# A change to a kernel

A Trainium2 kernel in raw Bass. Each change is traced through the code before it is run; then its result is given, and at the end why.

## The inputs

From the reference program:

~~~python
D_MODEL = 1024
BATCH = 1
SEQ = 256
DEPTH = 2
D_MIX = D_MODEL
DIFF_WIDTH = D_MIX // 2
DSA_WIDTH = D_MIX - DIFF_WIDTH
DIFF_HEADS = 4
DIFF_V_DIM = DIFF_WIDTH // DIFF_HEADS
DIFF_QK_DIM = DIFF_V_DIM // 2
DSA_HEADS = 4
DSA_HEAD_DIM = DSA_WIDTH // DSA_HEADS
IDX_HEADS = 8
IDX_DIM = 64
INDEX_TOPK = 256
ROPE_THETA = 500000.0
ROPE_FRACTION = 4
Q_BLOCK = 128
NORM_EPS = 1e-6
SUBLN_EPS = 1e-5
LN_EPS = 1e-6
SPLIT_SIZES = (
    DIFF_WIDTH, DIFF_WIDTH, DIFF_WIDTH, DIFF_WIDTH,
    DSA_WIDTH, DSA_WIDTH, DSA_WIDTH, DSA_WIDTH,
    IDX_HEADS * IDX_DIM, IDX_DIM, IDX_HEADS,
)
N_IN = sum(SPLIT_SIZES)
SPLIT_OFFSETS = [int(o) for o in np.cumsum(SPLIT_SIZES)[:-1]]
kernel_name = 'hybrid_diffattn_dsa_parallel_heads'
_drawn_inputs = setup_inputs
def setup_inputs(seed: int = 0) -> dict:
    key = jax.random.key(seed)
    ks = jax.random.split(key, 14)
    nrm = jax.random.normal
    f32 = jnp.float32
    return {
        'x': nrm(ks[0], (BATCH, SEQ, D_MODEL), f32),
        'positions': jnp.arange(SEQ, dtype=jnp.int32),
        'pre_norm_w': 1.0 + 0.02 * nrm(ks[1], (DEPTH, D_MODEL), f32),
        'post_norm_w': 1.0 + 0.02 * nrm(ks[2], (DEPTH, D_MODEL), f32),
        'w_in': nrm(ks[3], (DEPTH, D_MODEL, N_IN), f32) * D_MODEL ** -0.5,
        'w_out': nrm(ks[4], (DEPTH, D_MIX, D_MODEL), f32) * D_MIX ** -0.5,
        'lambda_q1': 0.1 * nrm(ks[5], (DEPTH, DIFF_QK_DIM), f32),
        'lambda_k1': 0.1 * nrm(ks[6], (DEPTH, DIFF_QK_DIM), f32),
        'lambda_q2': 0.1 * nrm(ks[7], (DEPTH, DIFF_QK_DIM), f32),
        'lambda_k2': 0.1 * nrm(ks[8], (DEPTH, DIFF_QK_DIM), f32),
        'diff_subln_w': 1.0 + 0.02 * nrm(ks[9], (DEPTH, DIFF_V_DIM), f32),
        'idx_k_norm_w': 1.0 + 0.02 * nrm(ks[10], (DEPTH, IDX_DIM), f32),
        'idx_k_norm_b': 0.02 * nrm(ks[11], (DEPTH, IDX_DIM), f32),
    }
def setup_inputs(seed=0):
    import zlib
    import numpy as np
    out = dict(_drawn_inputs(seed))
    spreads = {}
    factors = {}
    for name, (base, spread) in spreads.items():
        noise = np.random.default_rng([zlib.crc32(name.encode()), seed]).standard_normal(out[name].shape)
        drawn = base * np.exp(spread * noise) if base else spread * noise
        out[name] = __import__('jax').numpy.asarray(drawn.astype(out[name].dtype))
    for name, factor in factors.items():
        out[name] = (out[name] * factor).astype(out[name].dtype)
    return out
~~~

## The kernel

This version passes the check below. Parts that the changes do not touch are left out, as marked.

~~~python
from contextlib import ExitStack
import numpy as np
import concourse.bass as bass
from concourse import mybir
F32 = mybir.dt.float32
F32R = mybir.dt.float32r
BF16 = mybir.dt.bfloat16
I32 = mybir.dt.int32
ALU = mybir.AluOpType
ACT = mybir.ActivationFunctionType
AX = mybir.AxisListType
P = 128
DEPTH = 2
SEQ = 256
D_MODEL = 1024
WIDTH = 512
HEADS = 4
E = WIDTH // HEADS
DIFF_QK = E // 2
IDX_HEADS = 8
IDX_DIM = WIDTH // IDX_HEADS
# ... lines 22 to 26 left out
BLOCKS = SEQ // P
KT = D_MODEL // P
HALF = KT // 2
# ... lines 30 to 32 left out
DG, SG, IQ, TAIL, DQ, DK, SQ, SK, DV, SV = range(10)
COLUMNS = [(3, WIDTH), (7, WIDTH), (8, WIDTH), (9, IDX_DIM + IDX_HEADS), (0, WIDTH), (1, WIDTH),
           (4, WIDTH), (5, WIDTH), (2, WIDTH), (6, WIDTH)]
CHUNKS = len(COLUMNS)
IN_UNITS = 2 * CHUNKS
UNITS = IN_UNITS + 4
GROUPS = BLOCKS * CHUNKS
RING = 4
assert UNITS % RING == 0
REST = [(c, b) for c in range(2, CHUNKS) for b in range(BLOCKS)]
def order(layer):
    return ([(0, 0), (0, 1), (1, 0), (1, 1)] if layer == 0 else [(0, 0), (1, 0), (0, 1), (1, 1)]) + REST
def place(layer, chunk, b):
    return order(layer).index((chunk, b))
# ... lines 47 to 49 left out
ROW = dict(lq1=DIFF_QK, lk1=DIFF_QK, lq2=DIFF_QK, lk2=DIFF_QK, subln=E, ik_w=IDX_DIM, ik_b=IDX_DIM,
           post=D_MODEL, lam_init=1, one_minus=1)
AT = {}
for _name, _n in ROW.items():
# ... lines 54 to 60 stand in the diff
class Count:
    def __init__(self, sem, per_layer, before=0):
        self.sem, self.per_layer, self.before = sem, per_layer, before
    def at(self, layer, n):
        return layer * self.per_layer + (self.before + n)
def build_trunk(nc, x, positions, freqs, pre_t, rows, w_in, w_out, out):
    ctx = ExitStack()
    with ctx:
# ... lines 69 to 74 left out
        def count(name, per_layer, before=0):
            return Count(sem(name), per_layer, before)
        raw = sb("w_raw", [P, RING, HALF, WIDTH])
        w_hi = sb("w_hi", [P, RING, HALF, WIDTH], F32R)
        w_lo = sb("w_lo", [P, RING, HALF, WIDTH], F32R)
        h_hi = sb("h_hi", [P, KT, SEQ], F32R)
        h_lo = sb("h_lo", [P, KT, SEQ], F32R)
        m_hi = sb("m_hi", [P, HALF, SEQ], F32R)
        m_lo = sb("m_lo", [P, HALF, SEQ], F32R)
        xres = sb("xres", [P, BLOCKS, D_MODEL])
        gate = sb("gate", [P, BLOCKS, 2, WIDTH])
        nat = sb("nat", [P, 2, BLOCKS, WIDTH])
        v_diff = sb("v_diff", [P, BLOCKS, WIDTH])
        v_dsa = sb("v_dsa", [P, BLOCKS, WIDTH])
# ... lines 89 to 96 left out
        pbuf = sb("pbuf", [P, 4, WIDTH])
        pT = sb("pT", [P, 3, WIDTH])
# ... lines 99 to 116 left out
        ms_x, rx, ms_y, ry = st[:, 8:10], st[:, 10:12], st[:, 12:14], st[:, 14:16]
        ms_o, ro = st[:, 16:24], st[:, 24:32]
        ep = st[:, 32:48]
# ... lines 120 to 125 left out
        A = [pb("bank_a0", [P, WIDTH]), pb("bank_a1", [P, WIDTH])]
        S = [pb("bank_s0", [P, WIDTH]), pb("bank_s1", [P, WIDTH])]
        T = [pb("bank_t0", [P, WIDTH]), pb("bank_t1", [P, WIDTH])]
        O = [pb("bank_o0", [P, WIDTH]), pb("bank_o1", [P, WIDTH])]
        raw_landed = [count(f"raw_landed{i}", 16 * (UNITS // RING)) for i in range(RING)]
        hi_done = count("hi_done", UNITS)
# ... lines 132 to 135 left out
        out_unit_used = count("out_unit_used", 3, 1)
        proj_done = count("proj_done", GROUPS)
        proj_moved = count("proj_moved", GROUPS)
        y_done = count("y_done", 2, 1)
        y_read = count("y_read", 2, 2)
        x_landed = [sem(f"x_landed{b}") for b in range(BLOCKS)]
# ... lines 142 to 148 stand in the diff
        s_filled = count("s_filled", S_USES)
        s_freed = count("s_freed", S_USES)
        s_maxed = count("s_maxed", S_USES - S_DIFF0)
        idx_used = count("idx_used", S_DIFF0)
        o_filled = count("o_filled", 4)
        o_squared = count("o_squared", 2)
        x_squared = count("x_squared", 2)
        y_squared = count("y_squared", 2)
        mean_ready = count("mean_ready", 2)
        rx_ready = count("rx_ready", 2)
        ry_ready = count("ry_ready", 2)
        ro_ready = count("ro_ready", 2)
        ik_var = count("ik_var", 1)
        ik_rstd = count("ik_rstd", 1)
        ik_ready = count("ik_ready", 1)
        h_hi_done = count("h_hi_done", 4)
        h_lo_done = count("h_lo_done", 4)
# ... lines 166 to 181 left out
        def unit(ring, u):
            return ring[:, u % RING, :, 0:chunk_width(u)]
        def lo_of(u):
            return (lo_done_pool, u // RING + 1) if u % RING == 3 else (lo_done_dve, 3 * (u // RING) + u % RING + 1)
        def weights(layer, u):
            if u < IN_UNITS:
                part, width = COLUMNS[u // 2]
                k0, c0, w = u % 2 * HALF * P, part * WIDTH, w_in
            else:
                width = WIDTH
                k0, c0, w = (u - IN_UNITS) // 2 * HALF * P, (u - IN_UNITS) % 2 * WIDTH, w_out
            return w[layer, k0:k0 + HALF * P, c0:c0 + width].rearrange("(k p) n -> p k n", p=P)
        def param(name):
# ... lines 195 to 200 stand in the diff
        def _(sp):
            sp.dma_start(xres[:, 0, :], x[0, 0:P, :]).then_inc(x_landed[0], 16)
            sp.dma_start(raw[:, 0, 0:2, :], weights(0, 0)[:, 0:2, :]).then_inc(first_piece[0], 16)
            sp.dma_start(raw[:, 0, 2:HALF, :], weights(0, 0)[:, 2:HALF, :]).then_inc(raw_landed[0].sem, 16)
            sp.dma_start(xres[:, 1, :], x[0, P:SEQ, :]).then_inc(x_landed[1], 16)
            for u in range(1, RING):
                sp.dma_start(unit(raw, u), weights(0, u)).then_inc(raw_landed[u].sem, 16)
            sp.dma_start(prm[:, :], rows[0:1, :].to_broadcast([P, ROW_N])).then_inc(prm_landed.sem, 16)
            for layer in range(DEPTH):
                for u in range(UNITS - RING):
                    done, n = lo_of(u)
                    sp.wait_ge(done.sem, done.at(layer, n))
                    sp.dma_start(unit(raw, u + RING), weights(layer, u + RING)).then_inc(raw_landed[u % RING].sem, 16)
                if layer < DEPTH - 1:
                    for u in range(RING):
                        done, n = lo_of(UNITS - RING + u)
                        sp.wait_ge(done.sem, done.at(layer, n))
                        sp.dma_start(unit(raw, u), weights(layer + 1, u)).then_inc(raw_landed[u].sem, 16)
# ... lines 219 to 232 stand in the diff
                        mm = pe.transpose(T[n][:, k * P:(k + 1) * P], xres[:, b, at:at + P], ident[:, :])
                    mm.then_inc(t_filled.sem, 1)
            def body(layer):
                def bank_t(j):
                    pe.wait_ge(t_drained.sem, t_drained.at(layer, j - 1))
                    return T[j % 2]
                def bank_s(j):
                    if j < 2:
                        pe.wait_ge(y_read.sem, y_read.at(layer, 0))
                    else:
                        pe.wait_ge(s_freed.sem, s_freed.at(layer, j - 1))
                    return S[j % 2]
                def turn(j, parts):
                    bank = bank_t(j)
                    for n, part in enumerate(parts):
                        mm = pe.transpose(bank[:, n * P:(n + 1) * P], part, ident[:, :])
                    mm.then_inc(t_filled.sem, 1)
                def turn_nat(j, slot, rope):
# ... lines 251 to 292 stand in the diff
                        rows_h = slice(IDX_DIM * (h % 2), IDX_DIM * (h % 2 + 1))
                        mm = pe.matmul(bank[:, i * n:(i + 1) * n], iqT[rows_h, h // 2, b * P:(b + 1) * P],
                                       ikT[rows_h, 0:n], start=True, stop=True)
                    mm.then_inc(s_filled.sem, 1)
                def mask_bank(bank, masks, b):
                    n = P * (b + 1)
                    for i, m in enumerate(masks):
                        pe.matmul(bank[:, :].rearrange("p (r k) -> p r k", k=n), ident_b[:, :],
                                  m[:, None, :].to_broadcast([P, WIDTH // n, n]), start=(i == 0), stop=False)
                def diff_scores(j, b, heads):
                    bank, n, m = bank_s(j), P * (b + 1), j % 2
                    mask_bank(bank, [causal_b[:, P:SEQ] if b == 0 else causal_b[:, :]], b)
                    for i, h in enumerate(heads):
                        rows_m = slice(DIFF_QK * m, DIFF_QK * (m + 1))
                        mm = pe.matmul(bank[:, i * n:(i + 1) * n], dqT[rows_m, h, b * P:(b + 1) * P],
                                       dkT[rows_m, h, 0:n], start=False, stop=(i == len(heads) - 1))
                    mm.then_inc(s_filled.sem, 1)
                def dsa_scores(j, b, heads):
                    bank, n = bank_s(j), P * (b + 1)
                    pe.wait_ge(chosen_ready.sem, chosen_ready.at(layer, b + 1))
                    mask_bank(bank, [chosen[b][:, :]] + ([causal_b[:, P:SEQ]] if b == 0 else []), b)
                    for i, h in enumerate(heads):
                        mm = pe.matmul(bank[:, i * n:(i + 1) * n], sqT[:, h, b * P:(b + 1) * P],
                                       skT[:, h, 0:n], start=False, stop=(i == len(heads) - 1))
                    mm.then_inc(s_filled.sem, 1)
                def turn_probs(j, use, b, heads):
                    n = P * (b + 1)
                    turn(j, [pbuf[:, use % 4, i * n + t * P:i * n + (t + 1) * P] for i in range(heads) for t in range(b + 1)])
                def values(o, b, v, tiles, drained, moved):
                    pe.wait_ge(t_drained.sem, t_drained.at(layer, drained))
                    pe.wait_ge(proj_moved.sem, proj_moved.at(layer, moved))
                    pe.wait_ge(mixn_ready.sem, mixn_ready.at(layer, o - 1))
                    for h, parts in enumerate(tiles):
                        for t, part in enumerate(parts):
                            mm = pe.matmul(O[o % 2][:, h * E:(h + 1) * E], part, v[:, t, h * E:(h + 1) * E],
                                           start=(t == 0), stop=(t == len(parts) - 1))
                    mm.then_inc(o_filled.sem, 1)
                def slot(i, n):
                    return pT[:, i, n * P:(n + 1) * P]
                def turn_mix(j, i, o):
# ... lines 333 to 350 stand in the diff
                    second(1)
# ... lines 352 to 359 stand in the diff
                    second(g)
                turn_nat(T_IQ, 0, 1)
                first(9)
                pe.wait_ge(ik_ready.sem, ik_ready.at(layer, 1))
                turn(T_IK, [ik2[:, b, :, :].rearrange("p t d -> p (t d)") for b in range(BLOCKS)])
                second(9)
                first(10)
                pe.wait_ge(t_drained.sem, t_drained.at(layer, T_IK + 1))
# ... lines 368 to 381 left out
                pe.wait_ge(t_drained.sem, t_drained.at(layer, T_DK + 2))
                diff_scores(6, 0, range(HEADS))
                diff_scores(7, 0, range(HEADS))
                second(13)
                first(14)
                diff_scores(8, 1, (0, 1))
# ... lines 388 to 396 stand in the diff
                pe.wait_ge(combined.sem, combined.at(layer, 2))
                turn_probs(T_PD1A, 8, 1, 2)
# ... lines 399 to 407 stand in the diff
                second(17)
                first(18)
                dsa_scores(13, 1, (0, 1))
                dsa_scores(14, 1, (2, 3))
                values(1, 1, v_diff, [[slot(1 + h // 2, 2 * (h % 2) + t) for t in range(2)] for h in range(HEADS)],
                       T_PD1B + 1, place(layer, DV, 1) + 1)
                second(18)
                turn_mix(T_MD0, 0, 0)
                first(19)
                pe.wait_ge(s_freed.sem, s_freed.at(layer, 13))
# ... lines 418 to 434 stand in the diff
                pe.wait_ge(t_drained.sem, t_drained.at(layer, T_MD1 + 1))
                out_part(0, 1, 0).then_inc(out_unit_used.sem, 1)
                turn_mix(T_MS1, 1, 3)
                out_part(0, 1, 1).then_inc(out_unit_used.sem, 1)
                pe.wait_ge(t_drained.sem, t_drained.at(layer, T_MS1 + 1))
                out_part(1, 1, 0).then_inc(out_unit_used.sem, 1)
                if layer < DEPTH - 1:
                    turn_x(layer + 1, 0)
                out_part(1, 1, 1).then_inc(y_done.sem, 1)
# ... lines 444 to 448 left out
        def _(act):
            def split_hi(layer, u):
                if u >= RING:
                    v = u - RING
                    if v % 2 == 0:
                        act.wait_ge(first_half_used.sem, first_half_used.at(layer, v // 2 + 1))
                    else:
                        act.wait_ge(proj_done.sem, proj_done.at(layer, place(layer, v // 2, 1) + 1))
                act.wait_ge(raw_landed[u % RING].sem, raw_landed[u % RING].at(layer, 16 * (u // RING + 1)))
                act.activation(unit(w_hi, u), unit(raw, u), ACT.Copy).then_inc(hi_done.sem, 1)
            def x_hi(layer, b):
                for n in range(2):
                    j = 2 * b + n
                    act.wait_ge(t_drained.sem, t_drained.at(layer, j + 1))
# ... lines 463 to 469 stand in the diff
                def move(g):
                    chunk, b = order(layer)[g]
                    width = COLUMNS[chunk][1]
                    dst = {DG: gate[:, b, 0, :], SG: gate[:, b, 1, :], TAIL: ikn[:, b, :], DV: v_diff[:, b, :],
                           SV: v_dsa[:, b, :], IQ: nat[:, 0, b, :], DQ: nat[:, 1, b, :], DK: nat[:, 0, b, :],
                           SQ: nat[:, 1, b, :], SK: nat[:, 0, b, :]}[chunk]
                    act.wait_ge(proj_done.sem, proj_done.at(layer, g + 1))
# ... lines 477 to 480 left out
                def relu(j):
# ... lines 482 to 484 left out
                    act.activation(pbuf[:, j % 4, :], S[j % 2][:, :], ACT.Relu).then_inc(s_freed.sem, 1)
                def exps(j, b, n_rows):
# ... lines 487 to 490 left out
                    for i in range(n_rows):
                        ins = act.activation(pbuf[:, j % 4, i * n:(i + 1) * n], S[j % 2][:, i * n:(i + 1) * n], ACT.Exp,
                                             bias=neg_max[:, r + i:r + i + 1], accum_out=sums[:, r + i:r + i + 1])
                    ins.then_inc(s_freed.sem, 1)
                def square_o(b):
                    act.wait_ge(o_filled.sem, o_filled.at(layer, b + 1))
                    for h in range(HEADS):
                        ins = act.activation(mixn[:, b, h * E:(h + 1) * E], O[b][:, h * E:(h + 1) * E], ACT.Square,
# ... lines 499 to 508 stand in the diff
                if layer:
                    square_x(layer, 1)
                move(0)
                if layer:
                    x_hi(layer, 1)
                move(1)
                split_hi(layer, 4)
# ... lines 516 to 518 left out
                if layer:
                    split_hi(layer, 5)
                split_hi(layer, 6)
                move(3)
                split_hi(layer, 7)
                for g in range(5, 10):
# ... lines 525 to 533 stand in the diff
                split_hi(layer, 14)
                relu(4)
                relu(5)
                move(11)
# ... lines 538 to 564 left out
                split_hi(layer, 22)
                move(19)
                split_hi(layer, 23)
                square_y(0)
                if layer < DEPTH - 1:
                    act.wait_ge(out_unit_used.sem, out_unit_used.at(layer, 1))
# ... lines 571 to 580 stand in the diff
            act.dma_start(frq[:, :], freqs.to_broadcast([P, NF])).then_inc(small_landed, 16)
            act.wait_ge(first_piece[0], 16)
            act.activation(w_hi[:, 0, 0:2, :], raw[:, 0, 0:2, :], ACT.Copy).then_inc(first_piece[1], 1)
            x_hi(0, 0)
            act.wait_ge(raw_landed[0].sem, 16)
            act.activation(w_hi[:, 0, 2:HALF, :], raw[:, 0, 2:HALF, :], ACT.Copy).then_inc(hi_done.sem, 1)
# ... lines 587 to 596 left out
        def _(dve):
            steps = [0]
            def split_lo(layer, u):
                dve.wait_ge(hi_done.sem, hi_done.at(layer, u + 1))
                dve.tensor_tensor(unit(w_lo, u), unit(raw, u), unit(w_hi, u).bitcast(F32), ALU.subtract).then_inc(lo_done_dve.sem, 1)
            def drain_x(layer, b):
                for n in range(2):
# ... lines 604 to 610 stand in the diff
                for n in range(2):
                    j = 2 * b + n
                    dve.wait_ge(h_hi_done.sem, h_hi_done.at(layer, j + 1))
                    part = (slice(None), slice(HALF * n, HALF * (n + 1)), slice(b * P, (b + 1) * P))
                    dve.tensor_tensor(h_lo[part], pT[:, j % 3, :].rearrange("p (k t) -> p k t", k=HALF),
                                      h_hi[part].bitcast(F32), ALU.subtract).then_inc(h_lo_done.sem, 1)
            def body(layer):
                steps[0] = 0
                def mark(ins):
                    steps[0] += 1
                    ins.then_inc(dve_chain.sem, 1)
# ... lines 622 to 626 left out
                def drain(j, dst, scale=None):
                    dve.wait_ge(t_filled.sem, t_filled.at(layer, j + 1))
                    if scale is None:
                        ins = dve.tensor_copy(dst, T[j % 2][:, 0:dst.free_size()])
                    else:
                        ins = dve.tensor_scalar(dst, T[j % 2][:, :], scale, None, ALU.mult)
                    ins.then_inc(t_drained.sem, 1)
                def drain_pair(j, dst, scale=None):
                    for n in range(2):
                        drain(j + n, dst[:, 2 * n:2 * n + 2, :].rearrange("p f t -> p (f t)"), scale)
                def drain_mix(j, dst_hi, dst_lo, b):
                    dve.wait_ge(t_filled.sem, t_filled.at(layer, j + 1))
                    part = (slice(None), slice(0, HALF), slice(b * P, (b + 1) * P))
                    src = T[j % 2][:, :].rearrange("p (k t) -> p k t", k=HALF)
                    link(dve.tensor_copy(dst_hi[part], src))
                    dve.tensor_tensor(dst_lo[part], src, dst_hi[part].bitcast(F32), ALU.subtract).then_inc(t_drained.sem, 1)
                def index_key():
                    dve.wait_ge(proj_moved.sem, proj_moved.at(layer, place(layer, TAIL, 1) + 1))
# ... lines 645 to 689 left out
                def chosen_mask(b):
                    dve.tensor_scalar(chosen[b][:, :], work[b][:, :], TAKEN_ABOVE, NEG, ALU.is_gt, ALU.mult).then_inc(chosen_ready.sem, 1)
                def row_max(j, b, n_rows):
                    dve.wait_ge(s_filled.sem, s_filled.at(layer, j + 1))
                    r = 4 * (j % 4)
                    dve.tensor_reduce(neg_max[:, r:r + n_rows], S[j % 2][:, :].rearrange("p (r k) -> p r k", r=n_rows),
                                      AX.X, ALU.max, negate=True).then_inc(s_maxed.sem, 1)
                def combine(j, b, n_heads):
                    n, r = P * (b + 1), 4 * (j % 4)
                    dve.wait_ge(s_freed.sem, s_freed.at(layer, j + 2))
                    for at in (r, r + 4):
                        mark(dve.reciprocal(inv[:, at:at + n_heads], sums[:, at:at + n_heads]))
                    settle()
                    link(dve.tensor_scalar(inv[:, r + 4:r + 4 + n_heads], inv[:, r + 4:r + 4 + n_heads], neg_lam, None, ALU.mult))
                    for i in range(n_heads):
                        p1 = pbuf[:, j % 4 + 1, i * n:(i + 1) * n]
                        mark(dve.tensor_scalar(p1, p1, inv[:, r + 4 + i:r + 5 + i], None, ALU.mult))
                    settle()
                    for i in range(n_heads):
                        p0 = pbuf[:, j % 4, i * n:(i + 1) * n]
                        p1 = pbuf[:, j % 4 + 1, i * n:(i + 1) * n]
                        ins = dve.scalar_tensor_tensor(out=p0, in0=p0, scalar=inv[:, r + i:r + i + 1], in1=p1, op0=ALU.mult, op1=ALU.add)
                        if i < n_heads - 1:
                            mark(ins)
                    ins.then_inc(combined.sem, 1)
                def gated(o, scalars):
                    b, mixer = o % 2, o // 2
                    for h in range(HEADS):
                        part = slice(h * E, (h + 1) * E)
                        ins = dve.scalar_tensor_tensor(out=mixn[:, b, part], in0=O[b][:, part], scalar=scalars[h],
                                                       in1=gate[:, b, mixer, part], op0=ALU.mult, op1=ALU.mult)
                    ins.then_inc(mixn_ready.sem, 1)
                def gate_diff(b):
# ... lines 723 to 725 left out
                    gated(b, [ro[:, HEADS * b + h:HEADS * b + h + 1] for h in range(HEADS)])
                def gate_dsa(b):
                    for use in ((12,), (13, 14))[b]:
                        r, n = 4 * (use % 4), 4 if b == 0 else 2
                        mark(dve.reciprocal(inv[:, r:r + n], sums[:, r:r + n]))
# ... lines 731 to 745 stand in the diff
                dve.wait_ge(prm_landed.sem, prm_landed.at(layer, 16))
                lam_a, lam_b = pbuf[:, 0, 0:DIFF_QK], pbuf[:, 0, DIFF_QK:2 * DIFF_QK]
                mark(dve.tensor_tensor_reduce(lam_a, param("lq1"), param("lk1"), 1.0, 0.0, ALU.mult, ALU.add, lam_s[:, 0:1]))
                dve.tensor_tensor_reduce(lam_b, param("lq2"), param("lk2"), 1.0, 0.0, ALU.mult, ALU.add, lam_s[:, 1:2]).then_inc(lam_summed.sem, 1)
                split_lo(layer, 5)
                split_lo(layer, 6)
# ... lines 752 to 756 left out
                split_lo(layer, 12)
                drain(T_IK, ikT[:, :])
                split_lo(layer, 13)
                index_sum(0, 0, (0, 2, 4, 6))
                index_sum(1, 0, (1, 3, 5, 7))
# ... lines 762 to 770 stand in the diff
                choose(1, 3)
                row_max(6, 0, 4)
                row_max(7, 0, 4)
                split_lo(layer, 16)
                dve.wait_ge(lam_exped.sem, lam_exped.at(layer, 1))
                link(dve.tensor_tensor(neg_lam, lam_e[:, 1:2], lam_e[:, 0:1], ALU.subtract))
                link(dve.tensor_tensor(neg_lam, neg_lam, param("lam_init"), ALU.subtract))
                combine(6, 0, HEADS)
                row_max(8, 1, 2)
# ... lines 780 to 799 stand in the diff
                row_max(14, 1, 2)
                drain_mix(T_MD0, m_hi, m_lo, 0)
                gate_diff(1)
# ... lines 803 to 820 stand in the diff
            dve.nop().then_inc(y_done.sem, y_done.before)
            dve.nop().then_inc(y_read.sem, y_read.before)
# ... lines 823 to 837 stand in the diff
            for layer in range(DEPTH):
                body(layer)
        @block.gpsimd
        def _(pool):
            steps, setup = [0], [0]
            def root_x(layer, b):
                pool.wait_ge(x_squared.sem, x_squared.at(layer, b + 1))
                mean = ep[:, 4 + b:5 + b]
                pool.tensor_scalar(mean, ms_x[:, b:b + 1], 1.0 / D_MODEL, NORM_EPS, ALU.mult, ALU.add).then_inc(mean_ready.sem, 1)
                pool.wait_ge(mean_ready.sem, mean_ready.at(layer, b + 1))
                pool.tensor_tensor(rx[:, b:b + 1], mean, neg_half[:, 0:1], ALU.pow).then_inc(rx_ready.sem, 1)
            def settle_setup(ins):
                setup[0] += 1
                ins.then_inc(pool_setup, 1)
# ... lines 852 to 862 left out
            def rotary_angles():
                turn_parts = (6.28125, 0.0019350051879882812, 3.019916e-07)
                pi, magic = 3.1415925, 1.5 * 2.0 ** 23
                ang, whole, arg, product = trig[:, 0, :], trig[:, 1, :], trig[:, 2:4, :], trig[:, 6, :]
# ... lines 867 to 880 left out
            def body(layer):
# ... lines 882 to 889 left out
                def split_lo(u):
                    pool.wait_ge(hi_done.sem, hi_done.at(layer, u + 1))
                    pool.tensor_tensor(unit(w_lo, u), unit(raw, u), unit(w_hi, u).bitcast(F32), ALU.subtract).then_inc(lo_done_pool.sem, 1)
                def rope(chunk, heads, half, table):
# ... lines 894 to 904 left out
                    pool.tensor_tensor(v[:, :, 0:2 * half], c, s, ALU.add).then_inc(rope_done.sem, 1)
# ... lines 906 to 912 left out
                for b in range(BLOCKS):
                    pool.wait_ge(proj_moved.sem, proj_moved.at(layer, place(layer, DG, b) + 1))
                    g = gate[:, b, 0, :].rearrange("p (h e) -> p h e", h=HEADS)
                    pool.tensor_tensor(g, g, subln[:, None, :].to_broadcast([P, HEADS, E]), ALU.mult).then_inc(gate_ready.sem, 1)
                for g in range(4, GROUPS + 1):
# ... lines 918 to 931 left out
                    if g == 16:
                        rope(SK, HEADS, HS, 2)
                    if g in (18, 19):
                        b = g - 18
                        pool.wait_ge(o_squared.sem, o_squared.at(layer, b + 1))
                        part = slice(HEADS * b, HEADS * (b + 1))
                        inverse_root(ro[:, part], ms_o[:, part], ep[:, 8 + 4 * b:12 + 4 * b], 1.0 / E, SUBLN_EPS, ro_ready)
                    if (g + 3) % RING == 3:
                        split_lo(g + 3)
                for b in range(BLOCKS):
                    pool.wait_ge(y_squared.sem, y_squared.at(layer, b + 1))
                    link(pool.tensor_tensor(ms_y[:, b:b + 1], ep[:, 2 * b:2 * b + 1], ep[:, 2 * b + 1:2 * b + 2], ALU.add))
                    inverse_root(ry[:, b:b + 1], ms_y[:, b:b + 1], ep[:, 6 + b:7 + b], 1.0 / D_MODEL, NORM_EPS, ry_ready)
                    if b == 0 and layer < DEPTH - 1:
                        root_x(layer + 1, 0)
                assert steps[0] == POOL_STEPS, steps[0]
            settle_setup(pool.memset(ident[:, :], 0.0))
# ... lines 949 to 987 left out
~~~

## The check

Each version is built for the chip and then run in the instruction-level simulator with its race detector on. The run must end, and the outputs must be finite and agree with the reference within bounds. A version can fail by a data race, a semaphore race, a deadlock, NaN or inf, wrong values, a read of memory that it has not written, or a refusal by the build. The simulator fills memory that was never written with NaN and refuses most reads of bytes that still belong to an earlier tile.

## Change 1, to the kernel above

~~~diff
--- before.py
+++ after.py
@@ -54,7 +54,7 @@
     AT[_name] = (sum(ROW[x] for x in AT), sum(ROW[x] for x in AT) + _n)
 ROW_N = sum(ROW.values())
 T_IQ, T_IK, T_DQ, T_DK, T_SQ, T_PD0, T_PD1A = 4, 6, 7, 9, 11, 13, 14
-T_SK, T_PD1B, T_MD0, T_PS0, T_MD1, T_MS0, T_PS1, T_MS1 = 15, 17, 18, 19, 20, 21, 22, 24
+T_SK, T_PD1B, T_MD0, T_PS0, T_MD1, T_PS1A, T_PS1B, T_MS0, T_MS1 = 15, 17, 18, 19, 20, 21, 22, 23, 24
 T_USES = 25
 S_IDX, S_DIFF0, S_DIFF1, S_DSA0, S_DSA1 = 0, 6, 8, 12, 13
 S_USES = 15
@@ -142,7 +142,7 @@
         small_landed = sem("small_landed")
         pre_landed = sem("pre_landed")
         prm_landed = count("prm_landed", 16)
-        x_ready = count("x_ready", BLOCKS)
+        x_ready = count("x_ready", 2 * BLOCKS)
         out_landed = sem("out_landed")
         t_filled = count("t_filled", T_USES)
         t_drained = count("t_drained", T_USES, 1)
@@ -195,6 +195,7 @@
             a, b = AT[name]
             return prm[:, a:b]
         subln = param("subln")
+        y_w = pbuf[:, :, :].rearrange("p (b a) n -> p b (a n)", b=BLOCKS)
         ik_tmp = pbuf[:, 1, 0:2 * BLOCKS * 2 * HD].rearrange("p (t b d) -> p t b d", t=2, b=BLOCKS)
         block = ctx.enter_context(nc.Block())
         @block.sync
@@ -219,14 +220,16 @@
                     sp.wait_ge(y_read.sem, y_read.at(layer, 2))
                     sp.dma_start(prm[:, :], rows[layer + 1:layer + 2, :].to_broadcast([P, ROW_N])).then_inc(prm_landed.sem, 16)
             for b in range(BLOCKS):
-                sp.wait_ge(x_ready.sem, x_ready.at(DEPTH, b + 1))
-                sp.dma_start(out[0, b * P:(b + 1) * P, :], xres[:, b, :]).then_inc(out_landed, 16)
-            sp.wait_ge(out_landed, 16 * BLOCKS)
+                for n in range(2):
+                    part = slice(n * WIDTH, (n + 1) * WIDTH)
+                    sp.wait_ge(x_ready.sem, x_ready.at(DEPTH, 2 * b + n + 1))
+                    sp.dma_start(out[0, b * P:(b + 1) * P, part], xres[:, b, part]).then_inc(out_landed, 16)
+            sp.wait_ge(out_landed, 16 * 2 * BLOCKS)
         @block.tensor
         def _(pe):
             def turn_x(layer, b):
-                pe.wait_ge(x_ready.sem, x_ready.at(layer, b + 1))
                 for n in range(2):
+                    pe.wait_ge(x_ready.sem, x_ready.at(layer, 2 * b + n + 1))
                     pe.wait_ge(t_drained.sem, t_drained.at(layer, max(2 * b + n - 1, 0)))
                     for k in range(HALF):
                         at = (HALF * n + k) * P
@@ -251,42 +254,34 @@
                     pe.wait_ge(rope_done.sem, rope_done.at(layer, rope))
                     for n in range(2):
                         turn(j + n, [nat[:, slot, b, f * P:(f + 1) * P] for f in (2 * n, 2 * n + 1) for b in range(BLOCKS)])
-                def product(bank, xs, b, k, ring_slot, kk, width, start, stop):
-                    tok = slice(b * P, (b + 1) * P)
-                    x_hi, x_lo = xs
-                    whi = w_hi[:, ring_slot, kk, 0:width]
-                    wlo = w_lo[:, ring_slot, kk, 0:width]
-                    pe.matmul(bank[:, 0:width], x_hi[:, k, tok], whi, start=start, stop=False)
-                    pe.matmul(bank[:, 0:width], x_hi[:, k, tok], wlo, start=False, stop=False)
-                    return pe.matmul(bank[:, 0:width], x_lo[:, k, tok], whi, start=False, stop=stop)
+                def part_of(g, half):
+                    chunk, b = order(layer)[g]
+                    u, width, tok = 2 * chunk + half, COLUMNS[chunk][1], slice(b * P, (b + 1) * P)
+                    bank = A[g % 2][:, 0:width]
+                    whi, wlo = unit(w_hi, u), unit(w_lo, u)
+                    pe.wait_ge(hi_done.sem, hi_done.at(layer, u + 1))
+                    pe.wait_ge(h_hi_done.sem, h_hi_done.at(layer, 2 * b + half + 1))
+                    for kk in range(HALF):
+                        pe.matmul(bank, h_hi[:, HALF * half + kk, tok], whi[:, kk, :], start=half == 0 and kk == 0, stop=False)
+                    pe.wait_ge(h_lo_done.sem, h_lo_done.at(layer, 2 * b + half + 1))
+                    for kk in range(HALF):
+                        pe.matmul(bank, h_lo[:, HALF * half + kk, tok], whi[:, kk, :], start=False, stop=False)
+                    done, n = lo_of(u)
+                    pe.wait_ge(done.sem, done.at(layer, n))
+                    for kk in range(HALF):
+                        mm = pe.matmul(bank, h_hi[:, HALF * half + kk, tok], wlo[:, kk, :], start=False,
+                                       stop=half == 1 and kk == HALF - 1)
+                    return mm
                 def first(g):
-                    chunk, b = order(layer)[g]
                     if g < 2:
                         pe.wait_ge(y_read.sem, y_read.at(layer, -1))
                     else:
                         pe.wait_ge(proj_moved.sem, proj_moved.at(layer, g - 1))
-                    if b == 0:
-                        done, n = lo_of(2 * chunk)
-                        pe.wait_ge(done.sem, done.at(layer, n))
-                    if g == place(layer, 0, b):
-                        pe.wait_ge(h_hi_done.sem, h_hi_done.at(layer, 2 * b + 1))
-                        pe.wait_ge(h_lo_done.sem, h_lo_done.at(layer, 2 * b + 1))
-                    for kk in range(HALF):
-                        mm = product(A[g % 2], (h_hi, h_lo), b, kk, 2 * chunk % RING, kk, COLUMNS[chunk][1], kk == 0, False)
-                    if b == 1:
+                    mm = part_of(g, 0)
+                    if order(layer)[g][1] == 1:
                         mm.then_inc(first_half_used.sem, 1)
                 def second(g):
-                    chunk, b = order(layer)[g]
-                    if b == 0:
-                        done, n = lo_of(2 * chunk + 1)
-                        pe.wait_ge(done.sem, done.at(layer, n))
-                    if g == place(layer, 0, b):
-                        pe.wait_ge(h_hi_done.sem, h_hi_done.at(layer, 2 * b + 2))
-                        pe.wait_ge(h_lo_done.sem, h_lo_done.at(layer, 2 * b + 2))
-                    for kk in range(HALF):
-                        mm = product(A[g % 2], (h_hi, h_lo), b, HALF + kk, (2 * chunk + 1) % RING, kk, COLUMNS[chunk][1],
-                                     False, kk == HALF - 1)
-                    mm.then_inc(proj_done.sem, 1)
+                    part_of(g, 1).then_inc(proj_done.sem, 1)
                 def index_logits(j, b, heads):
                     bank, n = bank_s(j), P * (b + 1)
                     for i, h in enumerate(heads):
@@ -333,18 +328,19 @@
                     pe.wait_ge(mixn_ready.sem, mixn_ready.at(layer, o + 1))
                     turn(j, [mixn[:, i, k * P:(k + 1) * P] for k in range(HALF)])
                 def out_part(half, b, n):
-                    xs = (m_hi, m_lo) if half == 0 else (h_hi, h_lo)
-                    u = IN_UNITS + 2 * half + n
-                    if b == 0:
-                        done, at = lo_of(u)
-                        pe.wait_ge(done.sem, done.at(layer, at))
-                    for kk in range(HALF):
-                        mm = product((A, S)[b][n], xs, b, kk, u % RING, kk, WIDTH, half == 0 and kk == 0,
-                                     half == 1 and kk == HALF - 1)
+                    x_hi, x_lo = (m_hi, m_lo) if half == 0 else (h_hi, h_lo)
+                    u, tok = IN_UNITS + 2 * half + n, slice(b * P, (b + 1) * P)
+                    bank = (A, S)[b][n][:, :]
+                    done, at = lo_of(u)
+                    pe.wait_ge(done.sem, done.at(layer, at))
+                    for i, (x, w) in enumerate(((x_hi, w_hi), (x_lo, w_hi), (x_hi, w_lo))):
+                        for kk in range(HALF):
+                            mm = pe.matmul(bank, x[:, kk, tok], w[:, u % RING, kk, :], start=half == 0 and i == 0 and kk == 0,
+                                           stop=half == 1 and i == 2 and kk == HALF - 1)
                     return mm
                 if layer == 0:
+                    turn_x(layer, 1)
                     first(0)
-                    turn_x(layer, 1)
                     first(1)
                     second(0)
                     pe.wait_ge(masks_ready, 1)
@@ -352,8 +348,8 @@
                 else:
                     first(0)
                     second(0)
+                    turn_x(layer, 1)
                     first(1)
-                    turn_x(layer, 1)
                     second(1)
                 for g in range(2, 9):
                     first(g)
@@ -388,9 +384,9 @@
                 diff_scores(9, 1, (0, 1))
                 second(14)
                 turn_nat(T_SQ, 1, 4)
+                first(15)
                 pe.wait_ge(combined.sem, combined.at(layer, 1))
                 turn_probs(T_PD0, 6, 0, HEADS)
-                first(15)
                 diff_scores(10, 1, (2, 3))
                 diff_scores(11, 1, (2, 3))
                 second(15)
@@ -399,9 +395,9 @@
                 first(16)
                 second(16)
                 turn_nat(T_SK, 0, 5)
+                first(17)
                 pe.wait_ge(combined.sem, combined.at(layer, 3))
                 turn_probs(T_PD1B, 10, 1, 2)
-                first(17)
                 pe.wait_ge(t_drained.sem, t_drained.at(layer, T_SK + 2))
                 dsa_scores(12, 0, range(HEADS))
                 values(0, 0, v_diff, [[slot(0, h)] for h in range(HEADS)], T_PD0 + 1, place(layer, DV, 0) + 1)
@@ -418,17 +414,17 @@
                 turn_probs(T_PS0, 12, 0, HEADS)
                 second(19)
                 turn_mix(T_MD1, 1, 1)
+                values(2, 0, v_dsa, [[slot(0, h)] for h in range(HEADS)], T_PS0 + 1, place(layer, SV, 0) + 1)
+                pe.wait_ge(s_freed.sem, s_freed.at(layer, 15))
+                turn_probs(T_PS1A, 13, 1, 2)
+                pe.wait_ge(t_drained.sem, t_drained.at(layer, T_MD0 + 1))
+                out_part(0, 0, 0)
+                turn_probs(T_PS1B, 14, 1, 2)
+                turn_mix(T_MS0, 0, 2)
                 pe.wait_ge(proj_moved.sem, proj_moved.at(layer, GROUPS))
-                pe.wait_ge(t_drained.sem, t_drained.at(layer, T_MD0 + 1))
-                values(2, 0, v_dsa, [[slot(0, h)] for h in range(HEADS)], T_PS0 + 1, place(layer, SV, 0) + 1)
-                out_part(0, 0, 0)
-                turn_mix(T_MS0, 0, 2)
-                pe.wait_ge(s_freed.sem, s_freed.at(layer, 15))
-                turn_probs(T_PS1, 13, 1, 2)
-                turn_probs(T_PS1 + 1, 14, 1, 2)
                 out_part(0, 0, 1)
                 values(3, 1, v_dsa, [[slot(1 + h // 2, 2 * (h % 2) + t) for t in range(2)] for h in range(HEADS)],
-                       T_PS1 + 2, place(layer, SV, 1) + 1)
+                       T_PS1B + 1, place(layer, SV, 1) + 1)
                 pe.wait_ge(t_drained.sem, t_drained.at(layer, T_MS0 + 1))
                 out_part(1, 0, 0)
                 out_part(1, 0, 1).then_inc(y_done.sem, 1)
@@ -463,7 +459,7 @@
                     act.activation(h_hi[:, HALF * n:HALF * (n + 1), b * P:(b + 1) * P],
                                    pT[:, j % 3, :].rearrange("p (k t) -> p k t", k=HALF), ACT.Copy).then_inc(h_hi_done.sem, 1)
             def square_x(layer, b):
-                act.wait_ge(x_ready.sem, x_ready.at(layer, b + 1))
+                act.wait_ge(x_ready.sem, x_ready.at(layer, 2 * b + 2))
                 act.activation(nat[:, b, :, :].rearrange("p a n -> p (a n)"), xres[:, b, :], ACT.Square,
                                accum_out=ms_x[:, b:b + 1]).then_inc(x_squared.sem, 1)
             def body(layer):
@@ -499,10 +495,13 @@
                                              accum_out=ms_o[:, HEADS * b + h:HEADS * b + h + 1])
                     ins.then_inc(o_squared.sem, 1)
                 def square_y(b):
-                    act.wait_ge(y_done.sem, y_done.at(layer, b + 1))
                     bank = (A, S)[b]
                     for n in range(2):
-                        ins = act.activation(pbuf[:, 2 * b + n, :], bank[n][:, :], ACT.Square, accum_out=ep[:, 2 * b + n:2 * b + n + 1])
+                        if (b, n) == (1, 0):
+                            act.wait_ge(out_unit_used.sem, out_unit_used.at(layer, 3))
+                        else:
+                            act.wait_ge(y_done.sem, y_done.at(layer, b + 1))
+                        ins = act.activation(nat[:, b, n, :], bank[n][:, :], ACT.Square, accum_out=ep[:, 2 * b + n:2 * b + n + 1])
                     ins.then_inc(y_squared.sem, 1)
                 act.wait_ge(y_done.sem, y_done.at(layer, 0))
                 split_hi(layer, 3)
@@ -525,9 +524,9 @@
                     move(g - 1)
                     split_hi(layer, g + 3)
                 move(9)
+                split_hi(layer, 13)
                 relu(0)
                 relu(1)
-                split_hi(layer, 13)
                 move(10)
                 relu(2)
                 relu(3)
@@ -571,10 +570,10 @@
                     split_hi(layer + 1, 0)
                     act.wait_ge(out_unit_used.sem, out_unit_used.at(layer, 2))
                     split_hi(layer + 1, 1)
-                    square_x(layer + 1, 0)
-                    x_hi(layer + 1, 0)
                     act.wait_ge(out_unit_used.sem, out_unit_used.at(layer, 3))
                     split_hi(layer + 1, 2)
+                    x_hi(layer + 1, 0)
+                    square_x(layer + 1, 0)
                 square_y(1)
             act.dma_start(preT[:, :, :], pre_t.rearrange("p (l k) -> p l k", l=DEPTH)).then_inc(pre_landed, 16)
             act.dma_start(pos_i[:, :], positions).then_inc(small_landed, 16)
@@ -604,7 +603,7 @@
                     j = 2 * b + n
                     dve.wait_ge(t_filled.sem, t_filled.at(layer, j + 1))
                     if j == 3:
-                        dve.wait_ge(h_hi_done.sem, h_hi_done.at(layer, 1))
+                        dve.wait_ge(h_lo_done.sem, h_lo_done.at(layer, 1))
                     w = preT[:, layer, HALF * n:HALF * (n + 1)][:, :, None].to_broadcast([P, HALF, P])
                     dve.tensor_tensor(pT[:, j % 3, :].rearrange("p (k t) -> p k t", k=HALF),
                                       T[j % 2][:, :].rearrange("p (k t) -> p k t", k=HALF), w, ALU.mult).then_inc(t_drained.sem, 1)
@@ -731,15 +730,19 @@
                     settle()
                     dve.wait_ge(o_filled.sem, o_filled.at(layer, 3 + b))
                     gated(2 + b, [inv[:, (h if b == 0 else 4 * (1 + h // 2) + h % 2):][:, 0:1] for h in range(HEADS)])
+                def weight_y(b):
+                    dve.wait_ge(y_done.sem, y_done.at(layer, b + 1))
+                    for n in range(2):
+                        part = slice(n * WIDTH, (n + 1) * WIDTH)
+                        ins = dve.tensor_tensor(y_w[:, b, part], (A, S)[b][n][:, :], param("post")[:, part], ALU.mult)
+                    ins.then_inc(y_read.sem, 1)
                 def residual(b):
+                    dve.wait_ge(y_read.sem, y_read.at(layer, b + 1))
                     dve.wait_ge(ry_ready.sem, ry_ready.at(layer, b + 1))
                     for n in range(2):
-                        ins = dve.scalar_tensor_tensor(out=pbuf[:, 2 * b + n, :], in0=(A, S)[b][n][:, :], scalar=ry[:, b:b + 1],
-                                                       in1=param("post")[:, n * WIDTH:(n + 1) * WIDTH], op0=ALU.mult, op1=ALU.mult)
-                    ins.then_inc(y_read.sem, 1)
-                    dve.wait_ge(y_read.sem, y_read.at(layer, b + 1))
-                    xb = xres[:, b, :]
-                    dve.tensor_tensor(xb, xb, pbuf[:, 2 * b:2 * b + 2, :].rearrange("p a n -> p (a n)"), ALU.add).then_inc(x_ready.sem, 1)
+                        part = slice(n * WIDTH, (n + 1) * WIDTH)
+                        dve.scalar_tensor_tensor(out=xres[:, b, part], in0=y_w[:, b, part], scalar=ry[:, b:b + 1],
+                                                 in1=xres[:, b, part], op0=ALU.mult, op1=ALU.add).then_inc(x_ready.sem, 1)
                 if layer:
                     drain_x(layer, 1)
                 split_lo(layer, 4)
@@ -762,9 +765,9 @@
                 index_sum(2, 1, (0, 2))
                 index_sum(3, 1, (1, 3))
                 drain_pair(T_DQ, dqT, DIFF_QK ** -0.5)
+                split_lo(layer, 14)
                 index_sum(4, 1, (4, 6))
                 index_sum(5, 1, (5, 7))
-                split_lo(layer, 14)
                 choose(0, 8)
                 chosen_mask(0)
                 drain_pair(T_DK, dkT)
@@ -780,20 +783,20 @@
                 row_max(9, 1, 2)
                 split_lo(layer, 17)
                 drain_pair(T_SQ, sqT, E ** -0.5)
+                combine(8, 1, 2)
                 drain(T_PD0, pT[:, 0, :])
-                combine(8, 1, 2)
                 row_max(10, 1, 2)
                 row_max(11, 1, 2)
                 choose(1, 2)
                 combine(10, 1, 2)
                 drain(T_PD1A, pT[:, 1, :])
-                split_lo(layer, 18)
                 choose(1, 3)
                 chosen_mask(1)
                 drain_pair(T_SK, skT)
+                split_lo(layer, 18)
                 drain(T_PD1B, pT[:, 2, :])
+                row_max(12, 0, 4)
                 split_lo(layer, 20)
-                row_max(12, 0, 4)
                 gate_diff(0)
                 split_lo(layer, 21)
                 row_max(13, 1, 2)
@@ -803,18 +806,20 @@
                 drain(T_PS0, pT[:, 0, :])
                 split_lo(layer, 22)
                 drain_mix(T_MD1, m_hi, m_lo, 1)
+                drain(T_PS1A, pT[:, 1, :])
                 gate_dsa(0)
+                drain(T_PS1B, pT[:, 2, :])
                 drain_mix(T_MS0, h_hi, h_lo, 0)
-                drain(T_PS1, pT[:, 1, :])
-                drain(T_PS1 + 1, pT[:, 2, :])
                 gate_dsa(1)
+                weight_y(0)
+                residual(0)
                 drain_mix(T_MS1, h_hi, h_lo, 1)
-                residual(0)
                 if layer < DEPTH - 1:
                     split_lo(layer + 1, 0)
+                    drain_x(layer + 1, 0)
                     split_lo(layer + 1, 1)
-                    drain_x(layer + 1, 0)
                     split_lo(layer + 1, 2)
+                weight_y(1)
                 residual(1)
                 assert steps[0] == DVE_STEPS, steps[0]
             dve.nop().then_inc(out_unit_used.sem, out_unit_used.before)
@@ -823,15 +828,15 @@
             dve.nop().then_inc(t_drained.sem, t_drained.before)
             dve.nop().then_inc(mixn_ready.sem, mixn_ready.before)
             dve.wait_ge(x_landed[0], 16)
-            dve.nop().then_inc(x_ready.sem, 1)
-            dve.wait_ge(x_landed[1], 16)
-            dve.nop().then_inc(x_ready.sem, 1)
+            dve.nop().then_inc(x_ready.sem, 2)
             dve.wait_ge(pre_landed, 16)
             drain_x(0, 0)
             dve.wait_ge(first_piece[1], 1)
             dve.tensor_tensor(w_lo[:, 0, 0:2, :], raw[:, 0, 0:2, :], w_hi[:, 0, 0:2, :].bitcast(F32), ALU.subtract)
             dve.wait_ge(hi_done.sem, 1)
             dve.tensor_tensor(w_lo[:, 0, 2:HALF, :], raw[:, 0, 2:HALF, :], w_hi[:, 0, 2:HALF, :].bitcast(F32), ALU.subtract).then_inc(lo_done_dve.sem, 1)
+            dve.wait_ge(x_landed[1], 16)
+            dve.nop().then_inc(x_ready.sem, 2)
             drain_x(0, 1)
             split_lo(0, 1)
             split_lo(0, 2)
~~~

### Trace

1. The hunks, in order.
- Constants: T uses renumbered, `T_PS1A`=21, `T_PS1B`=22, `T_MS0`=23; bank is T[j%2].
- `x_ready` counts 4 per layer; SP output DMAs and `turn_x` wait per half.
- New view `y_w` over `pbuf`: block b covers slots 2b, 2b+1.
- `product` becomes `part_of`, with waits on `hi_done`, `h_hi_done`, `h_lo_done`, `lo_of`; `out_part` rewritten; banks A, S.
- PE order: `turn_x(layer, 1)` earlier, `first(15)`, `first(17)` earlier, tail reordered, `proj_moved` wait at `GROUPS` moved down.
- ACT: `square_x` wait; `square_y` writes `nat`, new wait for (1, 0); `split_hi(13)` earlier; tail reordered.
- DVE: `drain_x` waits `h_lo_done`; new `weight_y` reads A/S; `residual` rewritten; body and prologue reordered.

2. Do the `x_ready` counts fit? `per_layer`=4, `before`=0. The prologue adds 2+2, giving 4 = `at(1, 0)`. `residual(0)` of layer 0 raises 5, 6 and `residual(1)` 7, 8; `turn_x(1, 0)` waits 5, 6, `turn_x(1, 1)` 7, 8, `square_x(1, b)` 6, 8. SP waits 9, 10, 11, 12, all raised in layer 1, then 64 for four DMAs. The prologue jumps 0→2 and 2→4 while `turn_x(0, ·)` waits for 1 and 3; each of these values is first reached by one increment only, made after the matching `x_landed` wait. The counts agree.

3. T order. PE tail: 19, 20, `T_PS1A` 21, `T_PS1B` 22, `T_MS0` 23, `T_MS1` 24. DVE tail: `drain(T_PS0)`, `drain_mix(T_MD1)`, `drain(T_PS1A)`, `drain(T_PS1B)`, `drain_mix(T_MS0)`, `drain_mix(T_MS1)`: the same sequence. `values(3)` waits `T_PS1B + 1`=23, which with `before`=1 is met by the drain of j=22. `turn_mix(T_MS0)` needs `gate_dsa(0)`, which needs `values(2)`, issued earlier on PE. No cycle arises. `drain(T_PS1A)` overwrites `pT` slot 1 after `t_filled` 22, which follows `values(1)` on PE.

4. Is bank A[0] free for `out_part(0, 0, 0)` without the `GROUPS` wait? A[0] last held g=18. `values(2, ...)` precedes it and waits `proj_moved` at `place(layer, SV, 0) + 1`. SV=9; `REST` starts at index 4, so (9, 0) sits at 4+14=18, and the wait is 19, the move of g=18. A[1] (g=19) is written by `out_part(0, 0, 1)`, directly after the wait at `GROUPS`=20. Both banks are released in time.

5. `part_of` accumulation: `start` is set only at half 0, kk 0; `stop` at half 1 on the last `wlo` matmul; 12 matmuls a half, the same three products as before. Reuse of `w_hi`/`w_lo` slots is still gated by `first_half_used` and `proj_done` on the last matmul of each part. In layer 1, `turn_x(1, 1)` must precede `first(1)`, (0,0),(1,0): g=1 is b=0, so either order is live; its wait 7 needs `residual(1)`, which needs `y_done` 2 and ACT's `square_y(1)`, neither behind it. In layer 0, `turn_x(0, 1)` waits for 3, raised after `hi_done` 1 and `drain_x(0, 0)`; ACT reaches `hi_done` after `x_hi(0, 0)`, which needs only drains 0, 1. That chain ends.

6. `drain_x` at j=3 overwrites `pT` slot 0 and now waits `h_lo_done` 1. The `h_lo` op reads that slot after waiting `h_hi_done` j+1, so both readers are covered. The lines that call the `h_lo` step for block 0 are left out.

7. `square_y(1)`, n=0, reads S[0] after `out_unit_used` 3, raised by `out_part(1, 1, 0)`, the last matmul into S[0]. PE then writes T and S[1], other banks. For n=1 it waits `y_done` 2. This wait is sound.

8. `weight_y(0)` writes `y_w[:, 0]` = `pbuf` slots 0, 1. Last readers: `turn_probs` for uses 12 and 13 (slots 0, 1) on PE, both before the matmul that raises `y_done` 1. Slots 2, 3 are likewise free at `y_done` 2. `residual` waits `y_read` b+1 before reading `y_w`. `tensor_tensor` has one PSUM input, which is legal.

9. Who reads A[0], A[1] after `y_done` 1? Two engines.
- ACT: `act.wait_ge(y_done.sem, y_done.at(layer, b + 1))`, then `act.activation(nat[:, b, n, :], bank[n][:, :], ACT.Square, ...)`.
- DVE: `dve.wait_ge(y_done.sem, y_done.at(layer, b + 1))`, then `dve.tensor_tensor(y_w[:, b, part], (A, S)[b][n][:, :], ...)`.
Is there an order between them? In the old `residual` the DVE read followed `ry_ready`, which Pool raises after `y_squared`, so ACT had finished with the banks. The `ry_ready` wait now sits in `residual`, after `weight_y`. Before `weight_y(0)` DVE runs `gate_dsa(1)`, which waits `o_filled` 4 from PE; ACT's line before `square_y(0)` is `split_hi(layer, 23)`, needed by PE earlier. Both engines are released by value 2 of `y_done` in layer 0 (`at(0, 1)` with `before`=1) and both start on A[0], all 128 partitions. No printed wait ties either read to the other. The Trainium skill, PSUM — Partial Sum Buffer, states that two engines on one bank and quadrant at once raise a collision error, reads against reads included, and that the colliding readers mostly get wrong data. This is an unordered pair on one PSUM bank.

10. Does bank reuse hold? `first(0)` of layer 1 writes A[0] after `y_read.at(1, -1)` = 2+2−1 = 3, the first body increment of layer 0. That was raised after `ry_ready`; now `weight_y(0)` raises it with no dependence on `square_y(0)`. Is there another chain? `turn_x(1, 0)` precedes on PE and waits `x_ready` 5, from `residual(0)`, after `ry_ready` 1 and so after `y_squared` 1. A is covered. For S, `bank_s(0)` waits `y_read.at(1, 0)`=4 from `weight_y(1)`; `turn_x(1, 1)` earlier waits 7, behind `ry_ready` 2. S is covered too.

11. Block 1 repeats step 9: `weight_y(1)` reads S[0], S[1] after `y_done` 2; `square_y(1)` reads S[0] after `out_unit_used` 3 and S[1] after `y_done` 2. DVE's earlier `split_lo(layer + 1, 2)` waits only `hi_done`, which ACT raises before `square_y(1)`. The reads of S are unordered as well.

12. `nat` writes on ACT: `square_y(0)` writes `nat[:, 0]`, and `square_x(layer + 1, 0)` writes it again after waiting `x_ready` 6, which descends from `y_squared` 1. `nat[:, 1]` follows the same chain through 8. The last PE reads of `nat` (`T_SQ`, `T_SK`) precede `y_done` 1. `residual(0)` writes `xres` per half, and each half has its own increment.

13. Weighing. Counts, T order, A release and `pbuf`/`nat` reuse close on quoted waits, and no cycle shows in the printed lines. The missing order of step 9 holds on every schedule and is met first at the end of layer 0, when ACT's Square and DVE's `weight_y(0)` both read A[0]; step 11 comes after it. The forecast is a PSUM bank conflict reported as a data race, provided the detector counts a read pair on one bank.

Verdict before the run: it fails with a data race (chance of passing: 22 in 100).

### Result

The version failed with a data race.

~~~text
PsumBankConflict: PSUM bank conflict (core 0): Activation READ(bank_a0) and the earlier DVE READ(bank_a0) both use PSUM bank 0, partitions 0-31, and nothing orders them: the earlier instruction is DVE instruction #174 and engine Activation is only synchronized with DVE instructions through #167.
Prior Instruction I-2924 : DVE TensorTensor wait:S[y_done]>=2 out=[dt.float32@pbuf_set:[[2048, 128], [1, 512]]] in=[dt.float32@bank_a0_set:[[512, 128], [1, 512]], dt.float32@prm_set+512:[[1538, 128], [1, 512]]] op=AluOpType.mult 
Current Instruction I-2393 : ACT Activation wait:S[y_done]>=2 out=[dt.float32@nat_set:[[2048, 128], [1, 512]], dt.float32@st_set+32:[[160, 128], [1, 1]]] in=[dt.float32@bank_a0_set:[[512, 128], [1, 512]], 0, 1, 0] func=ActivationFunctionType.Square 
~~~

## Trying a fix

Step 9 found this fault: Activation's I-2393, `square_y(0)`, and DVE's I-2924, `weight_y(0)`, both read `bank_a0` at `y_done`>=2. Activation knows DVE only through #167, short of #174. Each `weight_y(b)` needs a `y_squared` wait, which also cures step 11's S pair.

~~~diff
--- before.py
+++ after.py
@@ -733,4 +733,5 @@
                 def weight_y(b):
                     dve.wait_ge(y_done.sem, y_done.at(layer, b + 1))
+                    dve.wait_ge(y_squared.sem, y_squared.at(layer, b + 1))
                     for n in range(2):
                         part = slice(n * WIDTH, (n + 1) * WIDTH)
~~~

`y_squared` rises on the second Square of each block, so both banks are read by Activation before DVE starts. `weight_y` still precedes the `ry_ready` wait. No cycle appears: `square_y(0)` needs only PE, and `square_y(1)` needs `residual(0)` and `drain_x(layer + 1, 0)`, both ahead of `weight_y(1)`. No count changes. The remaining risk is a later fault in the many reordered or left-out lines, which the printed waits do not show. Chance of passing: 86 in 100.

The patched version passed the check.

The run confirms that the added order ends the race for both blocks; the patched version was not run on a chip. The patch is a cure. It gives up DVE's read of a block's first bank during the second Square; one `y_squared` increment per bank would keep it. The kept `y_done` wait is now redundant. In layer 1 there is no `drain_x(layer + 1, 0)`, but `square_y(1)` needs `residual(0)` there too: it waits for `out_unit_used` 3, raised by `out_part(1, 1, 0)`, and PE issues that after a wait for the drain of `T_MS1`, which DVE runs after `residual(0)`.

## Why change 1 failed

The deciding rule comes from the Trainium skill, PSUM — Partial Sum Buffer: two engines may not use one bank and quadrant at once, reads against reads included. In the passing kernel the DVE read of the banks sat in `residual` behind `ry_ready`, which Pool raises after `y_squared`. By that page a chip would be harmed too where the reads overlap: a collision error and mostly wrong data for the readers.

The trace in hindsight. The forecast of a failure was right. Step 9 decided it with the true pair; the result settles step 13's doubt: a read pair on one bank counts. Step 11's second fault, on S, was not reached; the patched version orders it by the wait for `y_squared.at(layer, 2)`. Step 5 is false in "must precede `first(1)`": g=1 is block 0 there, so block 1 is first needed at g=2. Step 6 is false in its last sentence: the second loop of `drain_x` is the `h_lo` step, and the calls `drain_x(0, 0)` and `drain_x(layer + 1, 0)` are printed. The first call of `bank_s(0)` in step 10 is left out, but the lines of PE's `body` up to `turn_x(layer, 1)` are printed and hold no such call, so its order stands.

To carry over. When an engine's read or write of a PSUM bank is moved ahead of a wait, list every other engine that touches the same quadrant of that bank in the same window, readers included, and find the semaphore that orders each pair. Two readers released by the same producer increment are not ordered by it.
